# Two-layer fp32 trunk: convolution mixer, gated feed-forwards, spatial gating, layer norms

A Trainium2 kernel in raw Bass, and a series of changes to it. Each change is traced through the code, then its result is given.

The kernel streams 214 weight units through the four slots of `raw`; the scalar engine writes each unit's high part and, except for the units in `BY_DMA`, the vector engine the low part, and fp32 products are formed from such pairs on the tensor engine. `w_hi`, `w_lo` and `w_used` count units that are split and consumed, and `lo_of`, `split_at` and `wait_split` turn a unit number into a count, a slot and a wait. Feed-forward down projections combine block products in PSUM through `add`, whose reads are counted by `c_rd`. Each norm takes means on the vector engine, sums of squares on the scalar engine (`squared`) and roots on GpSimd (`root`), then `second_half` or, in `ffn_down`, `centred` and `normed` write `res`. The last norm (`n == 3`) has its own tail, which splits the last row tile's sum of squares into two halves and keeps its scaled rows in PSUM.

## The inputs

The reference program's inputs, by name, type and shape:

~~~text
x: float32 [1, 512, 1024]
conv_w_in: float32 [1, 1024, 2048]
conv_b_in: float32 [1, 2048]
conv_w_dw: float32 [1, 31, 1024]
conv_b_dw: float32 [1, 1024]
conv_ln_g: float32 [1, 1024]
conv_ln_b: float32 [1, 1024]
conv_w_out: float32 [1, 1024, 1024]
conv_b_out: float32 [1, 1024]
gmlp_w_in: float32 [1, 1024, 2048]
gmlp_b_in: float32 [1, 2048]
gmlp_ln_g: float32 [1, 1024]
gmlp_ln_b: float32 [1, 1024]
gmlp_w_s: float32 [1, 8, 128, 128]
gmlp_b_s: float32 [1, 8, 128]
gmlp_w_out: float32 [1, 1024, 1024]
gmlp_b_out: float32 [1, 1024]
ffn_w_up: float32 [2, 1024, 5632]
ffn_b_up: float32 [2, 5632]
ffn_w_dw: float32 [2, 3, 5632]
ffn_b_dw: float32 [2, 5632]
ffn_w_down: float32 [2, 2816, 1024]
ffn_b_down: float32 [2, 1024]
norm1_g: float32 [2, 1024]
norm1_b: float32 [2, 1024]
norm2_g: float32 [2, 1024]
norm2_b: float32 [2, 1024]
~~~

## The kernel

This version passes the check below. Parts that the changes do not touch are left out, as marked.

~~~python
import concourse.bass as bass
from concourse import mybir
P = 128
D = 1024
SEQ = 512
DEPTH = 2
NT = SEQ // P
KD = D // P
HID = 2816
KH = HID // P
KQ = KH // 2
HALF = 512
TAPS = 31
PAD = TAPS - 1
FTAPS = 3
FPAD = FTAPS - 1
GROUPS = 8
ALPHA = (2.0 * DEPTH) ** 0.25
EPS = 1e-5
UNIT = 1024
LINE = 64
ROW = 2048
U_CONV_IN = 0
U_CONV_OUT = U_CONV_IN + 2 * KD
U_UP0 = U_CONV_OUT + KD
DOWN = 3 * KQ + (KQ + 1) // 2
U_DOWN0 = U_UP0 + 2 * KH
U_GV = U_DOWN0 + DOWN
U_GU = U_GV + KD
U_GOUT = U_GU + KD
U_UP1 = U_GOUT + KD
U_DOWN1 = U_UP1 + 2 * KH
UNITS = U_DOWN1 + DOWN
U_DOWN = (U_DOWN0, U_DOWN1)
U_UP = (U_UP0, U_UP1)
SUMMED = DOWN - KQ
RAW = 4
RING = 4
LEAD = 3
FIRST = 2
SLICE = 2
LAST = 4
FOURTH = DOWN - 3 * KQ
EARLY = (U_UP0, U_GV, U_UP1)
BEFORE_EARLY = (U_UP0 - 1, U_UP1 - 1)
IS_EARLY = [u in BEFORE_EARLY or any(e <= u < e + RING for e in EARLY) for u in range(UNITS)]
IN_RING = [u for u in range(UNITS) if not IS_EARLY[u]]
LATE = UNITS - 4
PE_TAPS = [5, 5, 5, 5, 5, 5, 8] + [20]
GP_TAPS = [9, 9, 9, 9, 9, 9, 6]
LAST_PE = [17, 20]
LAST_GP = [9, 11]
PE_FROM = [TAPS - n for n in PE_TAPS]
DV_TAPS = [TAPS - n - g for n, g in zip(PE_TAPS, GP_TAPS)]
LAST_DV = [TAPS - n - g for n, g in zip(LAST_PE, LAST_GP)]
UNIT_BANKS = 3
PRODS = 4
AT_ONCE = PRODS + 1
ZC_PARTS = [0, 1, 2, 4, 6, KD]
LAST_AT = 11
UNIT_4_AT = 10
POOL_TILES = 2
POOL_LAST = [4, 4, 4, 3]
BY_DMA = range(LEAD + 2, U_CONV_OUT + 2)
HCOLS = SEQ // 2
HALVES = [slice(0, HCOLS), slice(HCOLS, SEQ)]
HT = NT // 2
ROOT_AT = 6
HALF_AT = 2
HQ = SEQ // 2
AHEAD = 4
SUM_DMAS = [6 * len(range(j, KQ, AHEAD)) + (KQ % 2 if j == (KQ - 1) % AHEAD else 0) for j in range(AHEAD)]
GROUP = 2
ROWS_AT = 7
NG = (KQ + GROUP - 1) // GROUP
READS = 12
(R_P1, R_P2, R_P3, R_P7, R_P7L, R_P4) = range(0, READS, 2)
C_CIN_B = 0
C_CDW_W = C_CIN_B + 2 * KD
C_CDW_B = C_CDW_W + KD * TAPS
C_CLN_G = C_CDW_B + KD
C_CLN_B = C_CLN_G + KD
C_GU_B = C_CLN_B + KD
C_FUP_B = C_GU_B + KD
C_FDW_W = C_FUP_B + DEPTH * KH * 2
C_FDW_B = C_FDW_W + DEPTH * KH * 2 * FTAPS
NPAR = C_FDW_B + DEPTH * KH * 2
(R_N1G, R_N1B, R_N2G, R_N2B, R_N3G, R_N3B, R_N4G, R_N4B, R_BO1, R_BO2, R_BO3, R_BO4,
 R_GVB, R_GLG, R_GLB, R_GBS, NROW) = range(17)
def build_trunk(nc, x_tm_d, x_fm_d, weights_d, params_d, rows_d, spatial_d, out_d):
    f32 = mybir.dt.float32
    f32r = mybir.dt.float32r
    ALU = mybir.AluOpType
    ACT = mybir.ActivationFunctionType
    base = (nc.sbuf_base + 63) // 64 * 64
    at = [base]
    def place(name, shape, dt, offset=None):
        size = 4
        for n in shape[1:]:
            size *= n
        if offset is None:
            offset = at[0]
            at[0] += (size + LINE - 1) // LINE * LINE
        return nc.alloc_sbuf_tensor_at(name, shape, dt, offset=offset)
# ... lines 105 to 140 left out
    def slot_of(tile, i):
        return tile[:, i, :, :]
# ... lines 143 to 155 left out
    CW = PAD + SEQ
# ... lines 157 to 181 left out
    uu = place("uu", [P, KD, SEQ], f32, h0 + 20480)
    gvrow = place("gvrow", [P, D], f32, h0 + 36864)
    glg = place("glg", [P, D], f32, h0 + 36864 + 4096)
    glb = place("glb", [P, D], f32, h0 + 36864 + 8192)
    vl = place("vl", [P, NT, D], f32r, h0 + 49152)
    vtm = place("vtm", [P, NT, D], f32, h0 + 65536)
    wsh = place("wsh", [P, GROUPS, P], f32r, h0 + 81920)
    wsl = place("wsl", [P, GROUPS, P], f32r, h0 + 81920 + 4096)
    summed_d = nc.dram_tensor("summed", (DEPTH, SUMMED, P, UNIT), f32, kind="Internal").ap()
    ps = nc.alloc_psum_tensor("ps", [P, 8, 512], f32)
    sem = nc.alloc_semaphore
    raw_in = [sem(f"raw_in{i}") for i in range(RAW)]
    first_in = [sem(f"first_in{i}") for i in range(KD // SLICE)]
    first_hi = sem("first_hi")
# ... lines 196 to 247 left out
    PAD_TAPS = 2 * 2 * FTAPS
# ... lines 249 to 284 left out
    XC = X0 + 2 * KD
    XN = [XC + 2 * NT * (n + 1) for n in range(3)]
    SUMS = (6, 3)
    CT = 7
    FM = (4, 6)
    LAST_BANK = (5, 3)
    OWN_BANK = 2
    ROOTS = 2
    LAST_SCALED, GROW_BANK = (4, 6, 4, 6), 0
    B0 = [0, 0, 4, 4]
    B1 = [4, 4, 0, 0]
    def split_at(u):
        if u in BEFORE_EARLY:
            return bh[:, :], bl[:, :]
        if IS_EARLY[u]:
            q = (u - max(e for e in EARLY if e <= u)) % RING
            return eh[q][:, :], el[q][:, :]
        if u >= LATE:
            k = slice(2 * (u - LATE), 2 * (u - LATE) + 2)
            return xh[:, k, :].rearrange("p k n -> p (k n)"), xl[:, k, :].rearrange("p k n -> p (k n)")
        q = IN_RING.index(u) % RING
        return wh[:, q, :], wl[:, q, :]
    def wait_split(eng, u):
        if u == BEFORE_EARLY[0]:
            eng.wait_ge(conv_c, KD + 1)
        elif u == BEFORE_EARLY[1]:
            eng.wait_ge(v_n, NT)
        elif u == U_GV:
            eng.wait_ge(w_used, U_GV - FOURTH)
        elif u == U_UP1:
            eng.wait_ge(sp, GROUPS)
        elif u >= LATE:
            eng.wait_ge(w_used, U_DOWN1)
        elif not IS_EARLY[u] and IN_RING.index(u) >= RING:
            eng.wait_ge(w_used, IN_RING[IN_RING.index(u) - RING] + 1)
    def products_before(j):
        return sum(GP_TAPS[:j])
    def adds_before(j):
        return sum(GP_TAPS[:j]) - j
    def last_products_before(h):
        return products_before(KD - 1) + sum(LAST_GP[:h])
    def last_adds_before(h):
        return adds_before(KD - 1) + sum(LAST_GP[:h]) - h
    def half_prod(m):
        return prods[:, (adds_before(KD - 1) + m // 2) % PRODS, m % 2 * HCOLS:(m % 2 + 1) * HCOLS]
    def lo_of(u):
        if u in BY_DMA:
            return lo_in[u % RAW], 16 * ((u - BY_DMA[0]) // RAW + 1)
        return w_lo, u + 1 - (len(BY_DMA) if u >= BY_DMA[0] else 0)
    def group(g):
        return slice(g * GROUP, min((g + 1) * GROUP, KQ))
    def products_at(n):
        return B0[n], B0[n] + 2, B1[n], B1[n] + 2, B0[n], B0[n] + 2, B1[n] + 2
    def first_parts(layer, g):
        return layer * 5 * NG + 2 * g
    def later_parts(layer, g):
        return layer * 5 * NG + 2 * NG + 2 * g
    def last_parts(layer, g):
        return layer * 5 * NG + 4 * NG + g
    def loads_of(slot):
        return 0 if slot < FIRST else 16
    def first_raw(layer):
        return U_DOWN[layer] - layer * (DOWN - KH)
# ... lines 348 to 354 left out
    def slice_of(tile, s):
        return tile[:, 0:FIRST, s * SLICE * P:(s + 1) * SLICE * P]
# ... lines 357 to 359 left out
    def _(eng):
        def load(slot, unit):
            eng.dma_start(raw[:, slot, :], source(unit)).then_inc(raw_in[slot], 16)
        def copies(layer, i):
            w1, w2 = weights_d[first_raw(layer) + i], weights_d[first_raw(layer) + KQ + i]
            to = summed_d[layer]
            eng.dma_start(to[i, :, 0:HALF], w1[:, 0:HALF]).then_inc(w_copied[i], 16)
            eng.dma_start(to[KQ + i, :, HALF:UNIT], w2[:, 0:HALF]).then_inc(w_copied[i], 16)
            eng.dma_start(to[KQ + i, :, 0:HALF], w2[:, HALF:UNIT]).then_inc(w_copied[i], 16)
        for k in range(KD):
            if k % SLICE == 0:
                cols = slice(k * P, (k + SLICE) * P)
                eng.dma_start(raw[:, 0:FIRST, cols], weights_d[0:FIRST, :, cols].rearrange("o p n -> p o n")
                              ).then_inc(first_in[k // SLICE], 16)
            eng.dma_start(xraw[:, k, :], x_fm_d[:, k, :]).then_inc(xfm_in[k], 16)
        load(2, 2)
        eng.dma_start(par[:, :], params_d).then_inc(par_in, 16)
        load(3, 3)
        for u in range(RAW, 2 * RAW):
            eng.wait_ge(*lo_of(u - RAW))
            load(u - RAW, u)
            t = u - RAW
            eng.dma_start(res[:, t, :], x_tm_d[t * P:(t + 1) * P, :]).then_inc(xtm_in, 16)
        eng.dma_start(brow[:, :], rows_d[R_BO1:R_BO1 + 1, :].partition_broadcast(P)).then_inc(bo1_in, 16)
        eng.dma_start(grow[:, :], rows_d[R_N1G:R_N1G + 1, :].partition_broadcast(P)).then_inc(norm_in, 16)
        eng.dma_start(brow_n[:, :], rows_d[R_N1B:R_N1B + 1, :].partition_broadcast(P)).then_inc(norm_in, 16)
        for u in range(2 * RAW, UNITS):
            eng.wait_ge(*lo_of(u - RAW))
            for layer in range(DEPTH):
                if u == U_DOWN[layer] + KQ:
                    for j in range(AHEAD):
                        eng.wait_ge(w_sum[j], 16 * SUM_DMAS[j] * (layer + 1))
            load(u % RAW, u)
            for layer in range(DEPTH):
                if 0 <= u - U_UP[layer] < KQ:
                    copies(layer, u - U_UP[layer])
        for t in range(NT):
            eng.wait_ge(x_ok, 3 * NT + t + 1)
            if t < NT - 1:
                eng.dma_start(out_d[t * P:(t + 1) * P, :], res[:, t, :]).then_inc(out_done, 16)
        eng.dma_start(out_d[SEQ - P:SEQ, 0:HALF], res[:, NT - 1, 0:HALF]).then_inc(out_done, 16)
        eng.wait_ge(x_ok, 4 * NT + 1)
        eng.dma_start(out_d[SEQ - P:SEQ, HALF:D], res[:, NT - 1, HALF:D]).then_inc(out_done, 16)
        eng.wait_ge(out_done, 16 * (NT + 1))
    @block.gpsimd
    def _(eng):
        def root(k, t, n):
            eng.wait_ge(eps_ok, k + 1)
            eng.tensor_tensor(rstd[:, t:t + n], veps[:, t:t + n], half_m[:, t:t + n], ALU.pow).then_inc(rstd_ok, 1)
# ... lines 409 to 508 left out
        def fourth_sum(to, i):
            return to[2 * KQ + i // 2, :, second if i % 2 else first]
# ... lines 511 to 531 left out
    def _(eng):
        def his(units):
            for u in units:
                if u < UNITS:
                    wait_split(eng, u)
                    eng.wait_ge(raw_in[u % RAW], loads_of(u % RAW) + u // RAW * 16)
                    eng.activation(split_at(u)[0], raw[:, u % RAW, :], ACT.Copy).then_inc(w_hi, 1)
                    if u in BY_DMA:
                        eng.activation(split_at(u)[1], raw[:, u % RAW, :], ACT.Copy, scale=-1.0).then_inc(w_neg, 1)
        def row(dst, r, s):
            eng.dma_start(dst, rows_d[r:r + 1, :].partition_broadcast(P)).then_inc(s, 16)
        def table_of(func):
            eng.activation(spare[:, :], half_m[:, :], func)
        eng.wait_ge(const_ok, 1)
        def norm_rows(n):
            row(grow[:, :], R_N1G + 2 * n, norm_in)
            row(brow_n[:, :], R_N1B + 2 * n, norm_in)
# ... lines 549 to 686 left out
        def squared(n, t):
            eng.wait_ge(mean_ok, n * NT + t + 1)
            eng.activation(squares[:, :], res[:, t, :], ACT.Square, bias=negm[:, t:t + 1],
                           accum_out=sqs[:, t:t + 1]).then_inc(sq_ok, 1)
        def block_hi(n, t, q):
            eng.wait_ge(xt, 2 * (n * NT + t) + q + 1)
            eng.activation(xh[:, 4 * q:4 * q + 4, t * P:(t + 1) * P],
                           ps[:, B0[n] + 2 * (t % 2) + q, :].rearrange("p (k n) -> p k n", k=4), ACT.Copy).then_inc(x_hi, 1)
        def norm(n):
            for t in range(NT):
                if n < 3 and t > 0:
                    block_hi(n, t - 1, 0)
                squared(n, t)
                if n < 3:
                    if t > 0:
                        block_hi(n, t - 1, 1)
                    if t in (0, 2):
                        his([EARLY[n] + 2 + t // 2])
            if n < 3:
                block_hi(n, NT - 1, 0)
                block_hi(n, NT - 1, 1)
        def ffn_up(layer, u0, bank0):
            first_tap = PAD_TAPS * (layer + 1) + 6 * KH * layer
            slot0 = IN_RING.index(u0 + RING) % RING
            def tile(i, q, ahead):
                pair = i * 2 + q
                done = first_tap + 6 * q
                ahead(2 * q)
                for v, (buf, signal) in enumerate(((gpad, g_in), (vpad, v_in))):
                    eng.wait_ge(w_used, i * 4 + (u0 + 2 * q + v + 1))
                    eng.wait_ge(tap, i * 12 + (done - 3 + 3 * v))
                    c = pair * 2 + (C_FUP_B + 2 * KH * layer + v)
                    eng.activation(buf[:, FPAD:], ps[:, bank0 + 2 * q + v, :], ACT.Identity,
                                   bias=par[:, bass.ds(c, 1)]).then_inc(signal, 1)
                    if v == 0:
                        ahead(2 * q + 1)
                eng.wait_ge(tap, i * 12 + (done + 3))
                eng.activation(gacc[:, :], gacc[:, :], ACT.Silu).then_inc(gs, 1)
                eng.wait_ge(pr, pair + (layer * KH + 1))
                h, f = ((a11h, a11), (a12h, a12))[q]
                eng.activation(h[:, bass.ds(i, 1), :], f[:, bass.ds(i, 1), :], ACT.Copy).then_inc(h_hi, 1)
            for q in range(2):
                tile(0, q, lambda c: his([u0 + c + LEAD] if c else []))
            with eng.Fori(1, KH // 2) as i:
                def ahead(c):
                    slot, part = (slot0 + c + LEAD) % RING, (u0 + c + LEAD) % RAW
                    eng.wait_ge(w_used, i * 4 + (u0 + c + LEAD - RING + 1))
                    eng.wait_ge(raw_in[part], i * 16 + loads_of(part) + 16 * ((u0 + c + LEAD) // RAW))
                    eng.activation(wh[:, slot, :], raw[:, part, :], ACT.Copy).then_inc(w_hi, 1)
                for q in range(2):
                    tile(i, q, ahead)
        def ffn_down(layer, n, u0, rows):
            def hi_of(to, of, g):
                eng.activation(to[:, group(g), :], of[:, group(g), :], ACT.Copy).then_inc(a_hi, 1)
            for i in range(3 * KQ):
                his([u0 + LEAD + i])
                if i == ROWS_AT:
                    rows()
                if i == KQ:
                    eng.wait_ge(c_rd, READS * layer + R_P1 + 2)
                    eng.activation(p16[:, :, :], ps[:, B0[n]:B0[n] + 2, :], ACT.Copy).then_inc(u_ok, 1)
                g, odd = divmod(i - 2, 2)
                if 0 <= g < NG and not odd:
                    eng.wait_ge(w_used, u0 + group(g).stop)
                    if g == 0:
                        eng.wait_ge(a_sum, 2 * KQ * (layer + 1))
                    hi_of(n5h, n5, g)
                    hi_of(s2h, s2, g)
                g, odd = divmod(i - KQ - 2, 2)
                if 0 <= g < NG and not odd:
                    eng.wait_ge(s4_sum, layer * NG + g + 1)
                    hi_of(s4h, s4, g)
# ... lines 759 to 764 left out
            if n == 3:
                eng.wait_ge(norm_in, 32 * 4)
                eng.wait_ge(q_ok, 4 * DEPTH)
                eng.activation(ps[:, GROW_BANK:GROW_BANK + 2, :], grow[:, :].rearrange("p (b n) -> p b n", b=2),
                               ACT.Copy).then_inc(grow_ok, 1)
            his([u0 + 3 * KQ + 3])
            if n == 3:
                his([u0 + 3 * KQ + 4, u0 + 3 * KQ + 5])
            squared(n, 0)
            if n < 3:
                his([u0 + 3 * KQ + 4])
            eng.wait_ge(sq_ok, n * NT + 1)
            squared(n, 1)
            if n < 3:
                his([u0 + 3 * KQ + 5])
                his([U_GV, U_GV + 1])
                block_hi(n, 0, 0)
                block_hi(n, 0, 1)
                his([U_GV + 2, U_GV + 3])
            else:
                t = NT - 1
                eng.wait_ge(sq_ok, n * NT + 2)
                eng.wait_ge(last_v, 1)
                eng.activation(squares[:, HALF:D], res[:, t, HALF:D], ACT.Square, bias=shift, accum_out=sq_half).then_inc(half_sq, 1)
                eng.wait_ge(half_sq, 1)
            squared(n, 2)
            if n < 3:
                block_hi(n, 1, 0)
                block_hi(n, 1, 1)
            if n == 3:
                eng.wait_ge(sq_ok, n * NT + 3)
                eng.wait_ge(c_rd, READS * layer + R_P4 + 2)
                eng.activation(squares[:, 0:HALF], res[:, t, 0:HALF], ACT.Square, bias=shift,
                               accum_out=sqs[:, t:t + 1]).then_inc(sq_ok, 1)
            if n < 3:
                squared(n, 3)
                for t in (2, 3):
                    block_hi(n, t, 0)
                    block_hi(n, t, 1)
        norm(0)
        ffn_up(0, U_UP0, 4)
        def first_rows():
            eng.wait_ge(res_ok, NT)
            row(brow[:, :], R_BO3, bo_in)
            norm_rows(1)
        eng.wait_ge(h_lo, KH)
        ffn_down(0, 1, U_DOWN0, first_rows)
        eng.wait_ge(w_used, U_GV)
        row(gvrow[:, :], R_GVB, gv_in)
        row(glg[:, :], R_GLG, gm_in)
        eng.wait_ge(x_ok, 2 * NT)
        eng.dma_start(wsraw[:, :, :], spatial_d).then_inc(gm_in, 16)
        row(bsrow[:, :, :].rearrange("p g t -> p (g t)"), R_GBS, gm_in)
        norm_rows(2)
        for h in range(2):
            for t in range(NT):
                eng.wait_ge(v_ev, h * NT + t + 1)
                eng.activation(vtm[:, t, h * HALF:(h + 1) * HALF], vtm[:, t, h * HALF:(h + 1) * HALF], ACT.Gelu).then_inc(v_gelu, 1)
                if h == 0:
                    his([U_GV + 4 + t])
            if h == 0:
                row(glb[:, :], R_GLB, gm_in)
                his(range(U_GU, U_GU + LEAD))
        his([U_GU + LEAD])
        eng.wait_ge(ws_m, 1)
        eng.activation(wsh[:, :, :], wsraw[:, :, :], ACT.Copy).then_inc(ws_hi, 1)
        def gelu_u(j):
            eng.wait_ge(w_used, U_GU + j + 1)
            eng.activation(uu[:, j, :], ps[:, 4 + j % 4, :], ACT.Gelu, bias=par[:, C_GU_B + j:C_GU_B + j + 1]).then_inc(u_gelu, 1)
        for j in range(KD - 1):
            gelu_u(j)
            his([U_GU + 4 + j])
            if j < NT:
                eng.wait_ge(v_n, j + 1)
                eng.activation(vh[:, j, :], vtm[:, j, :], ACT.Copy).then_inc(v_hi, 1)
        eng.wait_ge(res_ok, 2 * NT)
        row(brow[:, :], R_BO4, bo_in)
        for g in range(GROUPS):
            eng.wait_ge(us_s, g + 1)
            if g == 0:
                eng.wait_ge(w_used, U_GU + KD)
            eng.activation(xh[:, g, :], uu[:, g, :], ACT.Copy).then_inc(us_hi, 1)
            if g == 0:
                gelu_u(KD - 1)
            if g == 1:
                his([U_GOUT + 3])
            if g % 2 and g >= 3:
                his([U_GOUT + 4 + (g - 3) // 2])
        his(range(U_GOUT + 7, U_UP1 + 2))
        norm(2)
        ffn_up(1, U_UP1, 0)
        eng.wait_ge(h_lo, 2 * KH)
        ffn_down(1, 3, U_DOWN1, lambda: norm_rows(3))
    @block.vector
    def _(eng):
        def los(units):
            for u in units:
                if u < UNITS:
                    wait_split(eng, u)
                    eng.wait_ge(w_hi, u + 1)
                    h, l = split_at(u)
                    eng.tensor_tensor(l, raw[:, u % RAW, :], h.bitcast(f32), ALU.subtract).then_inc(w_lo, 1)
        seq = [0]
        def stat(ins):
# ... lines 869 to 874 left out
        for k in range(KD):
# ... lines 876 to 883 left out
            eng.wait_ge(x_hi, k + 1)
            eng.tensor_tensor(xl[:, k, :], xraw[:, k, :], xh[:, k, :].bitcast(f32), ALU.subtract).then_inc(x_lo, 1)
        eng.wait_ge(par_in, 16)
        n = stat(eng.tensor_copy(dwh[:, :], par[:, C_CDW_W:C_CDW_W + KD * TAPS]))
        eng.wait_ge(st_ok, n)
        eng.tensor_tensor(dwl[:, :], par[:, C_CDW_W:C_CDW_W + KD * TAPS], dwh[:, :].bitcast(f32), ALU.subtract).then_inc(dw_ok, 1)
        los([2])
        def gated_channels(j):
            eng.wait_ge(gate_s, j + 1)
            eng.wait_ge(w_used, 2 * j + 2)
            eng.scalar_tensor_tensor(out=glu[:, j % 2, PAD:CW], in0=ps[:, (2 * j + 1) % UNIT_BANKS, :], scalar=par[:, C_CIN_B + j:C_CIN_B + j + 1],
                                     in1=sig[:, :], op0=ALU.add, op1=ALU.mult).then_inc(glu_s, 1)
        def gated_low(j):
            eng.wait_ge(glu_hi, j + 1)
            eng.tensor_tensor(glul[:, j % 2, PAD:CW], glu[:, j % 2, PAD:CW], gluh[:, j % 2, PAD:CW].bitcast(f32),
                              ALU.subtract).then_inc(glu_lo, 1)
        taps_before = 0
        for j in range(KD - 1):
# ... lines 902 to 1031 left out
        def first_halves(n, u_half):
            eng.wait_ge(w_used, u_half)
            if n == 0:
                eng.wait_ge(res0_ok, 16 * NT)
            for t in range(NT):
                half_sum(n, t, 0)
        def second_half(n, t, u_end):
# ... lines 1039 to 1054 left out
            for c in ((slice(0, HALF), slice(HALF, D)) if last else (slice(0, D),)):
                eng.scalar_tensor_tensor(out=res[:, t, c], in0=scaled[:, c], scalar=rstd[:, t:t + 1], in1=brow_n[:, c],
                                         op0=ALU.mult, op1=ALU.add).then_inc(x_ok, 1)
        def block_lo(n, t):
            for q in range(2):
                eng.wait_ge(x_hi, XC + n * 2 * NT + 2 * t + q + 1)
                eng.tensor_tensor(xl[:, 4 * q:4 * q + 4, t * P:(t + 1) * P],
                                  ps[:, B0[n] + 2 * (t % 2) + q, :].rearrange("p (k n) -> p k n", k=4),
                                  xh[:, 4 * q:4 * q + 4, t * P:(t + 1) * P].bitcast(f32), ALU.subtract).then_inc(x_lo, 1)
        def norm(n, u_end):
            for t in range(NT):
                second_half(n, t, u_end)
                if n < 3 and t in (0, 2):
                    los([EARLY[n] + 2 + t // 2])
            if n < 3:
                block_lo(n, NT - 1)
        def residual(n):
            eng.wait_ge(bo_in, 16 * n)
            for t in range(NT):
                eng.scalar_tensor_tensor(out=res[:, t, :], in0=res[:, t, :], scalar=ALPHA, in1=brow[:, :],
                                         op0=ALU.mult, op1=ALU.add).then_inc(res_ok, 1)
        def ffn_up(layer, u0):
            slot0 = IN_RING.index(u0 + RING) % RING
            first_tap = PAD_TAPS * (layer + 1) + 6 * KH * layer
            eng.wait_ge(x_ok, (2 * layer + 1) * NT)
            eng.memset(gpad[:, 0:FPAD], 0.0).then_inc(tap, PAD_TAPS // 2)
            eng.memset(vpad[:, 0:FPAD], 0.0).then_inc(tap, PAD_TAPS // 2)
            eng.wait_ge(tap, first_tap)
            def tile(i, q, ahead):
                pair = i * 2 + q
                done = first_tap + 6 * q
                ahead(2 * q)
                for v, (buf, sums_v, signal) in enumerate(((gpad, gacc, g_in), (vpad, vacc, v_in))):
                    eng.wait_ge(signal, pair + (layer * KH + 1))
                    cb = pair * 2 + (C_FDW_B + 2 * KH * layer + v)
                    for k in range(FTAPS):
                        cw = pair * (2 * FTAPS) + (C_FDW_W + FTAPS * (2 * KH * layer + v) + FTAPS - 1 - k)
                        off = FPAD - k
                        if k == 0:
                            eng.tensor_scalar(sums_v[:, :], buf[:, off:off + SEQ], par[:, bass.ds(cw, 1)], par[:, bass.ds(cb, 1)],
                                              ALU.mult, ALU.add).then_inc(tap, 1)
                        else:
                            eng.wait_ge(tap, i * 12 + (done + 3 * v + k))
                            eng.scalar_tensor_tensor(out=sums_v[:, :], in0=buf[:, off:off + SEQ], scalar=par[:, bass.ds(cw, 1)],
                                                     in1=sums_v[:, :], op0=ALU.mult, op1=ALU.add).then_inc(tap, 1)
                eng.wait_ge(tap, i * 12 + (done + 6))
                eng.wait_ge(gs, pair + (layer * KH + 1))
                both = made[:, 2:5:2, bass.ds(i, 1), :] if q == 0 else made[:, 5:8:2, bass.ds(i, 1), :]
                eng.tensor_tensor(both.rearrange("p s o n -> p s (o n)"), gacc[:, :].rearrange("p (s n) -> p s n", s=2),
                                  vacc[:, :].rearrange("p (s n) -> p s n", s=2), ALU.mult).then_inc(pr, 1)
                ahead(2 * q + 1)
                eng.wait_ge(h_hi, pair + (layer * KH + 1))
                h, l, f = ((a11h, a11l, a11), (a12h, a12l, a12))[q]
                if q == 1:
                    eng.tensor_tensor(n5[:, bass.ds(i, 1), :], a21[:, bass.ds(i, 1), :], a22[:, bass.ds(i, 1), :],
                                      ALU.subtract).then_inc(a_sum, 1)
                eng.tensor_tensor(l[:, bass.ds(i, 1), :], f[:, bass.ds(i, 1), :], h[:, bass.ds(i, 1), :].bitcast(f32),
                                  ALU.subtract).then_inc(h_lo, 1)
                if q == 1:
                    eng.wait_ge(a_sum, i * 2 + (2 * KQ * layer + 1))
                    eng.tensor_tensor(s2[:, bass.ds(i, 1), :], n5[:, bass.ds(i, 1), :], a11[:, bass.ds(i, 1), :],
                                      ALU.subtract).then_inc(a_sum, 1)
            for q in range(2):
                tile(0, q, lambda c: los([u0 + c + LEAD] if c else []))
            residual(2 * layer + 1)
            with eng.Fori(1, KH // 2) as i:
                def ahead(c):
                    slot, part = (slot0 + c + LEAD) % RING, (u0 + c + LEAD) % RAW
                    eng.wait_ge(w_hi, i * 4 + (u0 + c + LEAD + 1))
                    eng.tensor_tensor(wl[:, slot, :], raw[:, part, :], wh[:, slot, :].bitcast(f32), ALU.subtract).then_inc(w_lo, 1)
                for q in range(2):
                    tile(i, q, ahead)
        def mean_of(n, t):
            eng.tensor_scalar(negm[:, t:t + 1], sums[:, t, 0:1], sums[:, t, 1:2], -1.0 / D, ALU.add, ALU.mult).then_inc(mean_ok, 1)
        def scaled_of(n, t, c):
            if n < 3:
                return scaled[:, c]
            b = LAST_SCALED[t]
            return ps[:, b:b + 2, :].rearrange("p b n -> p (b n)")[:, c]
        def centred(n, t):
            if t == 0:
                eng.wait_ge(norm_in, 32 * (n + 1))
            elif n < 3:
                eng.wait_ge(x_ok, n * NT + t)
            elif t >= 2:
                eng.wait_ge(x_ok, n * NT + t - 1)
            g = grow[:, :]
            if n == 3:
                eng.wait_ge(grow_ok, 1)
                g = ps[:, GROW_BANK:GROW_BANK + 2, :].rearrange("p b n -> p (b n)")
            eng.wait_ge(mean_ok, n * NT + t + 1)
            eng.scalar_tensor_tensor(out=scaled_of(n, t, slice(0, D)), in0=res[:, t, :], scalar=negm[:, t:t + 1], in1=g,
                                     op0=ALU.add, op1=ALU.mult).then_inc(nrm, 1)
        def normed(n, t):
            eng.wait_ge(nrm, n * NT + t + 1)
            eng.wait_ge(rstd_ok, ROOTS + n * NT + t + 1 + (NT if n >= 2 else 0))
            last = n == 3 and t == NT - 1
            for c in ((slice(0, HALF), slice(HALF, D)) if last else (slice(0, D),)):
                eng.scalar_tensor_tensor(out=res[:, t, c], in0=scaled_of(n, t, c), scalar=rstd[:, t:t + 1], in1=brow_n[:, c],
                                         op0=ALU.mult, op1=ALU.add).then_inc(x_ok, 1)
        def ffn_down(layer, n, u0):
            p1, p2, p5, p6, p3, p7, p4 = products_at(n)
            read = READS * layer
            def add(t, h, bank, sign, whole=False):
                part = res[:, t, h * HALF:(h + 1) * HALF]
                eng.scalar_tensor_tensor(out=part, in0=ps[:, bank, :], scalar=sign, in1=part, op0=ALU.mult, op1=ALU.add,
                                         accum_out=sums[:, t, h:h + 1] if whole else None).then_inc(c_rd, 1)
            def shared_sum(t):
                r12, r22 = res[:, t, HALF:D], res[:, NT // 2 + t, HALF:D]
                r21 = res[:, NT // 2 + t, 0:HALF]
                eng.tensor_tensor(r12, r12, p165[t][:, :], ALU.subtract).then_inc(q_add, 1)
                eng.tensor_tensor(r22, r22, p165[t][:, :], ALU.subtract).then_inc(q_add, 1)
                eng.tensor_tensor(r21, r21, p16[:, t, :], ALU.add).then_inc(q_add, 1)
            def lo_of_part(to, of, high, g, at):
                eng.wait_ge(a_hi, at + 1)
                eng.tensor_tensor(to[:, group(g), :], of[:, group(g), :], high[:, group(g), :].bitcast(f32),
                                  ALU.subtract).then_inc(a_lo, 1)
            for i in range(3 * KQ):
                if i == KQ:
                    eng.wait_ge(w_used, u0 + KQ)
                    add(0, 0, p1, 1.0)
                    add(1, 0, p1 + 1, 1.0)
                if i == 3 * KQ - 1:
                    if n == 3:
                        los([u0 + LEAD + i])
                    eng.wait_ge(p3_end, layer + 1)
                    eng.wait_ge(q_add, 6 * (layer + 1))
                    add(0, 1, p3, 1.0, True)
                    add(1, 1, p3 + 1, 1.0, True)
                    eng.wait_ge(c_rd, read + R_P3 + 1)
                    mean_of(n, 0)
                    eng.wait_ge(c_rd, read + R_P3 + 2)
                    mean_of(n, 1)
                if n < 3 or i < 3 * KQ - 1:
                    los([u0 + LEAD + i])
                else:
                    los([u0 + LEAD + i + 1])
                if i == KQ:
                    eng.wait_ge(c_rd, read + R_P1 + 2)
                    add(0, 0, p2, 1.0, True)
                    add(1, 0, p2 + 1, 1.0, True)
                if i == 2 * KQ:
                    eng.wait_ge(w_used, u0 + 2 * KQ)
                    eng.wait_ge(u_ok, layer + 1)
                    for t in range(NT // 2):
                        eng.tensor_tensor(p16[:, t, :], ps[:, p6 + t, :], p16[:, t, :], ALU.add).then_inc(q_ok, 1)
                        eng.wait_ge(q_ok, 4 * layer + 2 * t + 1)
                        eng.tensor_tensor(p165[t][:, :], p16[:, t, :], ps[:, p5 + t, :], ALU.subtract).then_inc(q_ok, 1)
                g, odd = divmod(i - 3, 2)
                if 0 <= g < NG and not odd:
# ... lines 1205 to 1222 left out
                    lo_of_part(a22l, a22, a22h, g, last_parts(layer, g))
            eng.wait_ge(w_used, u0 + 3 * KQ)
            add(2, 1, p7, 1.0, True)
            add(3, 1, p7 + 1, 1.0, True)
            add(2, 0, p7, -1.0)
            add(3, 0, p7 + 1, -1.0)
            if n == 3:
                eng.wait_ge(c_rd, read + R_P7 + 2)
                eng.tensor_scalar(shift, sums[:, NT - 1, 1:2], -1.0 / HALF, None, ALU.mult).then_inc(last_v, 1)
                centred(n, 0)
                los([u0 + 3 * KQ + 4])
                normed(n, 0)
                los([u0 + 3 * KQ + 5])
                centred(n, 1)
                eng.wait_ge(blk, blk_of[n] + 3)
                eng.wait_ge(c_rd, read + R_P7L + 1)
                add(2, 0, p4, 1.0, True)
                eng.wait_ge(c_rd, read + R_P4 + 1)
                mean_of(n, 2)
                eng.wait_ge(half_sq, 1)
                eng.tensor_scalar(eps_half, sq_half, 1.0 / D, EPS, ALU.mult, ALU.add).then_inc(last_v, 1)
                centred(n, 2)
                normed(n, 1)
                normed(n, 2)
                eng.wait_ge(w_used, u0 + DOWN)
                add(3, 0, p4 + 1, 1.0, True)
                eng.wait_ge(c_rd, read + R_P4 + 2)
                mean_of(n, 3)
                eng.wait_ge(mean_ok, n * NT + 4)
                eng.tensor_scalar(gap, shift, negm[:, NT - 1:NT], None, ALU.subtract).then_inc(last_v, 1)
                eng.wait_ge(last_v, 3)
                eng.scalar_tensor_tensor(out=eps_gap, in0=gap, scalar=gap, in1=eps_half, op0=ALU.mult,
                                         op1=ALU.subtract).then_inc(last_v, 1)
                centred(n, 3)
                normed(n, 3)
                return
            los([u0 + 3 * KQ + 3])
            centred(n, 0)
            los([u0 + 3 * KQ + 4])
            normed(n, 0)
            los([u0 + 3 * KQ + 5])
            centred(n, 1)
            normed(n, 1)
            los([U_GV, U_GV + 1])
            block_lo(n, 0)
            los([U_GV + 2])
            eng.wait_ge(blk, blk_of[n] + 3)
            eng.wait_ge(c_rd, read + R_P7L + 1)
            add(2, 0, p4, 1.0, True)
            eng.wait_ge(c_rd, read + R_P4 + 1)
            mean_of(n, 2)
            centred(n, 2)
            los([U_GV + 3])
            block_lo(n, 1)
            normed(n, 2)
            eng.wait_ge(w_used, u0 + DOWN)
            add(3, 0, p4 + 1, 1.0, True)
            eng.wait_ge(c_rd, read + R_P4 + 2)
            mean_of(n, 3)
            centred(n, 3)
            normed(n, 3)
            block_lo(n, 2)
            block_lo(n, 3)
        first_halves(0, U_CONV_OUT + 4)
        norm(0, U_UP0)
        ffn_up(0, U_UP0)
        ffn_down(0, 1, U_DOWN0)
        eng.wait_ge(gv_in, 16)
        for h in range(2):
            for t in range(NT):
                if h == 0 and t < NT - 1:
                    eng.wait_ge(blk, blk_gv + t + 1)
                else:
                    eng.wait_ge(w_used, U_GV + 4 * (h + 1))
                cols = slice(h * HALF, (h + 1) * HALF)
                eng.tensor_tensor(vtm[:, t, cols], ps[:, 4 - 4 * h + t, :], gvrow[:, cols], ALU.add).then_inc(v_ev, 1)
                if h == 0:
                    los([U_GV + 4 + t])
# ... lines 1301 to 1314 left out
        for t in range(NT):
# ... lines 1316 to 1320 left out
            eng.scalar_tensor_tensor(out=vtm[:, t, :], in0=vtm[:, t, :], scalar=rstd[:, t:t + 1], in1=glb[:, :],
                                     op0=ALU.mult, op1=ALU.add).then_inc(v_n, 1)
            los([U_GU + 4 + t])
            eng.wait_ge(v_hi, t + 1)
            eng.tensor_tensor(vl[:, t, :], vtm[:, t, :], vh[:, t, :].bitcast(f32), ALU.subtract).then_inc(v_lo, 1)
            if t == 0:
                eng.wait_ge(ws_hi, 1)
                eng.tensor_tensor(wsl[:, :, :], wsraw[:, :, :], wsh[:, :, :].bitcast(f32), ALU.subtract).then_inc(ws_lo, 1)
        def gated(g):
            eng.wait_ge(sp, g + 1)
            bias = bsrow[:, g:g + 1, :].broadcast_to([P, NT, P])
            s_g = ps[:, g % 4, :].rearrange("p (n t) -> p n t", n=NT)
            eng.tensor_tensor(s_g, s_g, bias, ALU.add).then_inc(sp_b, 1)
            eng.wait_ge(sp_b, g + 1)
            eng.wait_ge(u_gelu, g + 1)
            eng.tensor_tensor(uu[:, g, :], ps[:, g % 4, :], uu[:, g, :], ALU.mult).then_inc(us_s, 1)
        los(range(U_GU + 8, U_GU + 10))
        gated(0)
        gated(1)
        los([U_GU + 10])
        for g in range(GROUPS):
            eng.wait_ge(us_hi, g + 1)
            eng.tensor_tensor(xl[:, g, :], uu[:, g, :], xh[:, g, :].bitcast(f32), ALU.subtract).then_inc(us_lo, 1)
            if g + 2 < GROUPS:
                gated(g + 2)
# ... lines 1346 to 1355 left out
    def _(eng):
        def up(w, bank, cols=slice(0, SEQ), tiles=range(KD)):
            w_h, w_l = w
            for k in tiles:
# ... lines 1360 to 1363 left out
            return mm
        def down(u, c, t, bank, st_h, st_l, k, first, last):
            h, l = split_at(u)
            w_h, w_l = h[:, c * HALF:(c + 1) * HALF], l[:, c * HALF:(c + 1) * HALF]
# ... lines 1368 to 1370 left out
            return eng.matmul(ps[:, bank + t, :], s_l, w_h, start=False, stop=last)
        def down_by_k(u0, n, bank, st_h, st_l, k0, kn, before=None):
            for i in range(n):
                eng.wait_ge(*lo_of(u0 + i))
                for c in range(2):
                    k = k0 + 2 * i + c
                    if before is not None:
                        before(k)
                    for t in range(NT):
                        mm = down(u0 + i, c, t, bank, st_h, st_l, k, k == 0, k == kn - 1)
                mm.then_inc(w_used, 1)
        def down_by_block(u0, n, bank, st_h, st_l, k0, kn, after, before=None):
            for t in range(NT):
                if before is not None:
                    before(t)
                for i in range(n):
                    if t == 0:
                        eng.wait_ge(*lo_of(u0 + i))
                    for c in range(2):
                        k = k0 + 2 * i + c
                        mm = down(u0 + i, c, t, bank, st_h, st_l, k, k == 0, k == kn - 1)
                    if t == NT - 1:
                        mm.then_inc(w_used, 1)
                if t < NT - 1:
                    mm.then_inc(blk, 1)
                after(t)
# ... lines 1397 to 1511 left out
        def after(n):
            def f(t):
                if t > 0 and n < 3:
                    block_fm(n, t - 1)
            return f
        def wait_x(n, t):
            eng.wait_ge(x_lo, XC + n * 2 * NT + 2 * (t + 1))
# ... lines 1519 to 1539 left out
        def ffn(layer, n, u_up, u_down):
# ... lines 1541 to 1621 left out
            for i in range(by_k, KQ):
                mm = fourth(i, (0,))
            mm.then_inc(blk, 1)
            if n < 3:
                block_fm(n, 0)
# ... lines 1627 to 1633 left out
        def last_block(t):
            if t < 2:
                block_fm(1, 2 + t)
        down_by_block(U_GV, 4, 4, xh, xl, 0, KD, last_block, lambda t: wait_x(1, t))
        down_by_k(U_GV + 4, 4, 0, xh, xl, 0, KD)
        def spatial(g):
            if g == 0:
                eng.wait_ge(ws_lo, 1)
                eng.wait_ge(v_lo, NT)
            if g >= 4:
                eng.wait_ge(us_s, g - 3)
            for n in range(NT):
                o = ps[:, g % 4, n * P:(n + 1) * P]
                a, b = vh[:, n, g * P:(g + 1) * P], vl[:, n, g * P:(g + 1) * P]
                eng.matmul(o, a, wsh[:, g, :], start=True, stop=False)
                eng.matmul(o, a, wsl[:, g, :], start=False, stop=False)
                mm = eng.matmul(o, b, wsh[:, g, :], start=False, stop=True)
            mm.then_inc(sp, 1)
        for j in range(KD):
            eng.wait_ge(*lo_of(U_GU + j))
            if j < 4:
                eng.wait_ge(v_ev, j + 1)
            else:
# ... lines 1657 to 1659 left out
                spatial(2 * (j - KD + 2))
                spatial(2 * (j - KD + 2) + 1)
        def gated(k):
            if k == 0:
                eng.wait_ge(u_gelu, KD)
            eng.wait_ge(us_lo, k + 1)
            if k + 4 < GROUPS:
                spatial(k + 4)
        down_by_k(U_GOUT, 4, 4, xh, xl, 0, KD, gated)
        down_by_block(U_GOUT + 4, 4, 0, xh, xl, 0, KD, after(2))
        ffn(1, 3, U_UP1, U_DOWN1)
    block.__exit__(None, None, None)
def kernel(**inputs):
    import numpy as np
# ... lines 1674 to 1676 left out
    def up_units(w):
        return w.reshape(KD, P, -1, P).transpose(2, 1, 0, 3).reshape(-1, P, UNIT)
    def down_units(w):
        return w.reshape(-1, 2, P, 2, HALF).transpose(3, 0, 2, 1, 4).reshape(-1, P, UNIT)
    def interleaved(first, second):
        return np.stack([up_units(first), up_units(second)], 1).reshape(-1, P, UNIT)
# ... lines 1683 to 1690 left out
    def columns(v):
        return v.reshape(-1, P).T
    def pairs(v):
        v = v.reshape(DEPTH, -1, 2, KH, P)
        return v.transpose(4, 0, 3, 2, 1).reshape(P, -1)
# ... lines 1696 to 1715 left out
    args = [nc.dram_tensor(k, v.shape, mybir.dt.from_np(v.dtype), kind="ExternalInput").ap() for k, v in arrays.items()]
    out = nc.dram_tensor("d_out", (SEQ, D), mybir.dt.float32, kind="ExternalOutput").ap()
# ... lines 1718 to 1721 left out
~~~

## The check

Each version is built for the chip and then run in the instruction-level simulator with its race detector on. The run must end, and the outputs must be finite and agree with the reference within bounds. A version can fail by a data race (a PSUM bank conflict among them), a semaphore race, a deadlock, NaN or inf, wrong values, a read of memory that it has not written, or a refusal by the build. The simulator fills memory that was never written with NaN and refuses most reads of bytes that still belong to an earlier tile.

## Change 1, to the kernel above

~~~diff
--- before.py
+++ after.py
@@ -792,7 +792,6 @@
                 block_hi(n, 1, 0)
                 block_hi(n, 1, 1)
             if n == 3:
-                eng.wait_ge(sq_ok, n * NT + 3)
                 eng.wait_ge(c_rd, READS * layer + R_P4 + 2)
                 eng.activation(squares[:, 0:HALF], res[:, t, 0:HALF], ACT.Square, bias=shift,
                                accum_out=sqs[:, t:t + 1]).then_inc(sq_ok, 1)
~~~

The change removes the scalar engine's `sq_ok` wait at `n * NT + 3` before the last half-row `ACT.Square` in `ffn_down`. Two things are to be checked: whether the remaining `c_rd` wait places that write of `squares` after `squared(n, 2)` has finished, and whether the two `sq_ok` increments still reach their waiters only when the matching column of `sqs` is complete.

`squared(n, 2)` writes all of `squares` and `sqs[:, 2:3]`, and makes increment 15 of `sq_ok`. The half-row Square still waits for `READS * layer + R_P4 + 2` = 24 on `c_rd`. `add` raises `c_rd` 12 times per layer, so 24 is `add(3, 0, p4 + 1, 1.0, True)`, which follows `normed(n, 2)` on the vector queue. `normed(n, 2)` waits for `rstd_ok` at 2 + 12 + 3 + 4 = 21 and multiplies by `rstd[:, 2:3]`, a factor that depends on the sum of squares in `sqs[:, 2:3]`.

The kernel above passes the race detector, so an order from `squared(n, 2)` to `normed(n, 2)` exists. The deleted wait guarded only an instruction that starts after `normed(n, 2)`, so it was no part of that order. `c_rd` at 24 therefore implies that `squares` is free.

`sq_ok` goes to 15 with column 2 and to 16 with column 3. The second of these writes starts after the first has finished, so each count still means that its own column is complete. The other half-row sum goes to `sq_half` under `half_sq`.

Verdict: it passes the check.

Result: the version passed the check.

## Change 2, to the kernel above

~~~diff
--- before.py
+++ after.py
@@ -185,8 +185,7 @@
     glb = place("glb", [P, D], f32, h0 + 36864 + 8192)
     vl = place("vl", [P, NT, D], f32r, h0 + 49152)
     vtm = place("vtm", [P, NT, D], f32, h0 + 65536)
-    wsh = place("wsh", [P, GROUPS, P], f32r, h0 + 81920)
-    wsl = place("wsl", [P, GROUPS, P], f32r, h0 + 81920 + 4096)
+    wsp = place("wsp", [P, GROUPS, 2, P], f32r, h0 + 81920)
     summed_d = nc.dram_tensor("summed", (DEPTH, SUMMED, P, UNIT), f32, kind="Internal").ap()
     ps = nc.alloc_psum_tensor("ps", [P, 8, 512], f32)
     sem = nc.alloc_semaphore
@@ -749,6 +748,7 @@
                 if 0 <= g < NG and not odd:
                     eng.wait_ge(w_used, u0 + group(g).stop)
                     if g == 0:
+                        eng.wait_ge(h_lo, KH * (layer + 1))
                         eng.wait_ge(a_sum, 2 * KQ * (layer + 1))
                     hi_of(n5h, n5, g)
                     hi_of(s2h, s2, g)
@@ -807,7 +807,6 @@
             eng.wait_ge(res_ok, NT)
             row(brow[:, :], R_BO3, bo_in)
             norm_rows(1)
-        eng.wait_ge(h_lo, KH)
         ffn_down(0, 1, U_DOWN0, first_rows)
         eng.wait_ge(w_used, U_GV)
         row(gvrow[:, :], R_GVB, gv_in)
@@ -827,7 +826,7 @@
                 his(range(U_GU, U_GU + LEAD))
         his([U_GU + LEAD])
         eng.wait_ge(ws_m, 1)
-        eng.activation(wsh[:, :, :], wsraw[:, :, :], ACT.Copy).then_inc(ws_hi, 1)
+        eng.activation(wsp[:, :, 0, :], wsraw[:, :, :], ACT.Copy).then_inc(ws_hi, 1)
         def gelu_u(j):
             eng.wait_ge(w_used, U_GU + j + 1)
             eng.activation(uu[:, j, :], ps[:, 4 + j % 4, :], ACT.Gelu, bias=par[:, C_GU_B + j:C_GU_B + j + 1]).then_inc(u_gelu, 1)
@@ -853,7 +852,6 @@
         his(range(U_GOUT + 7, U_UP1 + 2))
         norm(2)
         ffn_up(1, U_UP1, 0)
-        eng.wait_ge(h_lo, 2 * KH)
         ffn_down(1, 3, U_DOWN1, lambda: norm_rows(3))
     @block.vector
     def _(eng):
@@ -1097,12 +1095,13 @@
                             eng.wait_ge(tap, i * 12 + (done + 3 * v + k))
                             eng.scalar_tensor_tensor(out=sums_v[:, :], in0=buf[:, off:off + SEQ], scalar=par[:, bass.ds(cw, 1)],
                                                      in1=sums_v[:, :], op0=ALU.mult, op1=ALU.add).then_inc(tap, 1)
+                    if v == 0:
+                        ahead(2 * q + 1)
                 eng.wait_ge(tap, i * 12 + (done + 6))
                 eng.wait_ge(gs, pair + (layer * KH + 1))
                 both = made[:, 2:5:2, bass.ds(i, 1), :] if q == 0 else made[:, 5:8:2, bass.ds(i, 1), :]
                 eng.tensor_tensor(both.rearrange("p s o n -> p s (o n)"), gacc[:, :].rearrange("p (s n) -> p s n", s=2),
                                   vacc[:, :].rearrange("p (s n) -> p s n", s=2), ALU.mult).then_inc(pr, 1)
-                ahead(2 * q + 1)
                 eng.wait_ge(h_hi, pair + (layer * KH + 1))
                 h, l, f = ((a11h, a11l, a11), (a12h, a12l, a12))[q]
                 if q == 1:
@@ -1325,15 +1324,20 @@
             eng.tensor_tensor(vl[:, t, :], vtm[:, t, :], vh[:, t, :].bitcast(f32), ALU.subtract).then_inc(v_lo, 1)
             if t == 0:
                 eng.wait_ge(ws_hi, 1)
-                eng.tensor_tensor(wsl[:, :, :], wsraw[:, :, :], wsh[:, :, :].bitcast(f32), ALU.subtract).then_inc(ws_lo, 1)
+                eng.tensor_tensor(wsp[:, :, 1, :], wsraw[:, :, :], wsp[:, :, 0, :].bitcast(f32), ALU.subtract).then_inc(ws_lo, 1)
         def gated(g):
             eng.wait_ge(sp, g + 1)
             bias = bsrow[:, g:g + 1, :].broadcast_to([P, NT, P])
-            s_g = ps[:, g % 4, :].rearrange("p (n t) -> p n t", n=NT)
-            eng.tensor_tensor(s_g, s_g, bias, ALU.add).then_inc(sp_b, 1)
-            eng.wait_ge(sp_b, g + 1)
+            both = ps[:, 2 * (g % 2):2 * (g % 2) + 2, :].rearrange("p b (h x t) -> p (b h) x t", h=2, x=2)
+            s_g, low = both[:, :, 0, :], both[:, :, 1, :]
+            low_b = vtm[:, 0, g % 2 * SEQ:(g % 2 + 1) * SEQ].rearrange("p (n t) -> p n t", n=NT)
+            eng.tensor_tensor(low_b, low, bias, ALU.add).then_inc(sp_b, 1)
+            eng.wait_ge(sp_b, 2 * g + 1)
+            eng.tensor_tensor(s_g, s_g, low_b, ALU.add).then_inc(sp_b, 1)
+            eng.wait_ge(sp_b, 2 * g + 2)
             eng.wait_ge(u_gelu, g + 1)
-            eng.tensor_tensor(uu[:, g, :], ps[:, g % 4, :], uu[:, g, :], ALU.mult).then_inc(us_s, 1)
+            u_g = uu[:, g, :].rearrange("p (n t) -> p n t", n=NT)
+            eng.tensor_tensor(u_g, s_g, u_g, ALU.mult).then_inc(us_s, 1)
         los(range(U_GU + 8, U_GU + 10))
         gated(0)
         gated(1)
@@ -1640,14 +1644,13 @@
             if g == 0:
                 eng.wait_ge(ws_lo, 1)
                 eng.wait_ge(v_lo, NT)
-            if g >= 4:
-                eng.wait_ge(us_s, g - 3)
+            if g >= 2:
+                eng.wait_ge(us_s, g - 1)
             for n in range(NT):
-                o = ps[:, g % 4, n * P:(n + 1) * P]
+                bank, c = 2 * (g % 2) + n // 2, n % 2 * 2 * P
                 a, b = vh[:, n, g * P:(g + 1) * P], vl[:, n, g * P:(g + 1) * P]
-                eng.matmul(o, a, wsh[:, g, :], start=True, stop=False)
-                eng.matmul(o, a, wsl[:, g, :], start=False, stop=False)
-                mm = eng.matmul(o, b, wsh[:, g, :], start=False, stop=True)
+                eng.matmul(ps[:, bank, c:c + 2 * P], a, wsp[:, g, :, :].rearrange("p x t -> p (x t)"), start=True, stop=False)
+                mm = eng.matmul(ps[:, bank, c:c + P], b, wsp[:, g, 0, :], start=False, stop=True)
             mm.then_inc(sp, 1)
         for j in range(KD):
             eng.wait_ge(*lo_of(U_GU + j))
@@ -1663,8 +1666,8 @@
             if k == 0:
                 eng.wait_ge(u_gelu, KD)
             eng.wait_ge(us_lo, k + 1)
-            if k + 4 < GROUPS:
-                spatial(k + 4)
+            if k > 0 and k + 3 < GROUPS:
+                spatial(k + 3)
         down_by_k(U_GOUT, 4, 4, xh, xl, 0, KD, gated)
         down_by_block(U_GOUT + 4, 4, 0, xh, xl, 0, KD, after(2))
         ffn(1, 3, U_UP1, U_DOWN1)
~~~

The change packs `wsh` and `wsl` into `wsp` so that one wide matmul forms two products in `spatial`, and moves an `h_lo` wait and an `ahead` call. Two things are to be checked: whether `spatial` and `gated` hand over the two bank pairs through `sp` and `us_s` without overlap or deadlock, and whether the moved `ahead` and `h_lo` wait keep every needed order.

`spatial(g)` writes banks `2 * (g % 2) + n // 2`: 0 and 1 for even groups, 2 and 3 for odd ones. Each `n` ends its sum before the next `start=True`, which, by the Trainium skill's PSUM page, clears bits and not data. `gated(g)` waits for `sp` at g + 1 and raises `us_s` on its last PSUM read. Its `low_b` reuses `vtm[:, 0, :]`: that `sp` wait rests on `v_lo` at NT, by which `vtm` has been read, and for g >= 2 on `gated(g - 2)`, the last user of the same half. `spatial(g)` waits for `us_s` at g - 1, which is `gated(g - 2)`, the reader of the same pair.

Groups 0 to 3 leave in the `j` loop and 4 to 7 at k = 1 to 4. At step k, `us_lo` at k + 1 comes behind `gated(k + 1)` on the vector queue, so `us_s` at k + 2 is reachable. `gated(k + 2)` needs a group issued before step k. No circle forms.

The scalar engine calls its `ahead(2 * q + 1)` right after the `v == 0` activation, so the vector engine's earlier call finds its `w_hi`; each unit is split once, in unchanged order. The `h_lo` counts stay 22 and 44 and precede the first `hi_of`; the `his` calls ahead of them keep their own `w_used` and `raw_in` waits.

Verdict: it passes the check.

Result: the version passed the check.

## Change 3, to the kernel above

~~~diff
--- before.py
+++ after.py
@@ -1185,10 +1185,7 @@
                     mean_of(n, 0)
                     eng.wait_ge(c_rd, read + R_P3 + 2)
                     mean_of(n, 1)
-                if n < 3 or i < 3 * KQ - 1:
-                    los([u0 + LEAD + i])
-                else:
-                    los([u0 + LEAD + i + 1])
+                los([u0 + LEAD + i])
                 if i == KQ:
                     eng.wait_ge(c_rd, read + R_P1 + 2)
                     add(0, 0, p2, 1.0, True)
@@ -1226,36 +1223,6 @@
             add(3, 1, p7 + 1, 1.0, True)
             add(2, 0, p7, -1.0)
             add(3, 0, p7 + 1, -1.0)
-            if n == 3:
-                eng.wait_ge(c_rd, read + R_P7 + 2)
-                eng.tensor_scalar(shift, sums[:, NT - 1, 1:2], -1.0 / HALF, None, ALU.mult).then_inc(last_v, 1)
-                centred(n, 0)
-                los([u0 + 3 * KQ + 4])
-                normed(n, 0)
-                los([u0 + 3 * KQ + 5])
-                centred(n, 1)
-                eng.wait_ge(blk, blk_of[n] + 3)
-                eng.wait_ge(c_rd, read + R_P7L + 1)
-                add(2, 0, p4, 1.0, True)
-                eng.wait_ge(c_rd, read + R_P4 + 1)
-                mean_of(n, 2)
-                eng.wait_ge(half_sq, 1)
-                eng.tensor_scalar(eps_half, sq_half, 1.0 / D, EPS, ALU.mult, ALU.add).then_inc(last_v, 1)
-                centred(n, 2)
-                normed(n, 1)
-                normed(n, 2)
-                eng.wait_ge(w_used, u0 + DOWN)
-                add(3, 0, p4 + 1, 1.0, True)
-                eng.wait_ge(c_rd, read + R_P4 + 2)
-                mean_of(n, 3)
-                eng.wait_ge(mean_ok, n * NT + 4)
-                eng.tensor_scalar(gap, shift, negm[:, NT - 1:NT], None, ALU.subtract).then_inc(last_v, 1)
-                eng.wait_ge(last_v, 3)
-                eng.scalar_tensor_tensor(out=eps_gap, in0=gap, scalar=gap, in1=eps_half, op0=ALU.mult,
-                                         op1=ALU.subtract).then_inc(last_v, 1)
-                centred(n, 3)
-                normed(n, 3)
-                return
             los([u0 + 3 * KQ + 3])
             centred(n, 0)
             los([u0 + 3 * KQ + 4])
~~~

The change deletes the vector engine's separate `n == 3` tail in `ffn_down`, so the last layer runs the common tail and the common `los` call. Two things are to be checked: whether `last_v` still reaches the count that the scalar engine awaits, and whether the `los` and `block_lo` calls of the common tail have matching units and `x_hi` increments when `n == 3`.

The printed `last_v` increments, on `shift`, `eps_half`, `gap` and `eps_gap`, stood in the deleted lines, while the scalar engine keeps `eng.wait_ge(last_v, 1)`. Its queue stops there, after `squared(n, 1)`. In the common tail `block_lo(3, 0)` waits for `x_hi` at XC + 25, but `block_hi` runs only for `n < 3` and gives 24 increments past XC. Both places are deadlocks, which show only when nothing else can move.

A third place comes earlier. At i = 32 with u0 = 175, the kept lines under `if i == 3 * KQ - 1:` call `los` on unit 210 when `n == 3`. After the two `mean_of` calls, the new `los([u0 + LEAD + i])` splits unit 210 again. Its low part is `xl[:, 0:2, :]`.

The first call brings `w_lo` to 198, exactly `lo_of(210)` = 210 + 1 - 13, so the matmuls of that unit may read `xl`. The second call rewrites the same bytes. Its waits, `w_used` at 175 and `w_hi` at 211, are already met and say nothing about those matmuls. The read and the second write are unordered.

Verdict: it fails with a data race.

Result: the version failed with a data race.

~~~text
RaceCondition: Single-core race (core 0)
READ(xl_64) without proper synchronization with prior op WRITE(xl_64) which is DVE instruction #1099, but this READ is only synchronized with DVE instructions through #1094.
Prior Instruction I-4564 : DVE TensorTensor wait:S[w_hi]>=211 out=[dt.float32r@xl_64_set:[[4096, 128], [1, 1024]]] in=[dt.float32@raw_60_set+2048:[[4096, 128], [1, 1024]], dt.float32@xh_63_set:[[4096, 128], [1, 1024]]] op=AluOpType.subtract  update:S[w_lo]++1
Current Instruction I-8253 :  PE Matmult out=[dt.float32@ps_set+1024:[[4096, 128], [1, 512]]] in=[dt.float32r@xl_64_set:[[4096, 128], [1, 512]], dt.float32r@parts_77_set+17920:[[22528, 128], [1, 128]]] start_tensor_calc=False stop_tensor_calc=False tile_size=(128, 128) tile_position=(0, 0) 
~~~

## Change 4, on top of change 1

~~~diff
--- before.py
+++ after.py
@@ -783,10 +783,8 @@
                 his([U_GV + 2, U_GV + 3])
             else:
                 t = NT - 1
-                eng.wait_ge(sq_ok, n * NT + 2)
                 eng.wait_ge(last_v, 1)
                 eng.activation(squares[:, HALF:D], res[:, t, HALF:D], ACT.Square, bias=shift, accum_out=sq_half).then_inc(half_sq, 1)
-                eng.wait_ge(half_sq, 1)
             squared(n, 2)
             if n < 3:
                 block_hi(n, 1, 0)
~~~

The change removes the scalar engine's `sq_ok` wait before the half-row `ACT.Square` into `squares[:, HALF:D]`, and the `half_sq` wait after it. Two things are to be checked: whether the write of `squares` by `squared(n, 1)` is still ordered before the half-row write, and whether the half-row write is still ordered before `squared(n, 2)` writes all of `squares`.

`squared(n, 1)` writes all 1024 columns of `squares` and signals its end by `sq_ok` at 14. The half-row Square writes columns 512 to 1023 of the same buffer and now waits only for `last_v` at 1. That increment is the vector engine's `shift`, which needs `sums[:, NT - 1, 1:2]` from the `p7 + 1` bank and waits for `c_rd`. Neither is a result of a Square. The two writes have only their queue order, and the Trainium skill's VectorE page reports stale data between consecutive instructions of one engine without a semaphore, a ScalarE case included. The first write may still run when the second starts: a race on `squares`.

`squared(n, 2)` waits for `mean_ok` at 15, raised by `mean_of(n, 2)`. On the vector queue that stands before `eng.wait_ge(half_sq, 1)`, so the half-row write is not ordered before `squared(n, 2)` either. This second fault lies later in the scalar queue, so the first pair is met first.

The sums go to `sqs[:, 1:2]` and `sq_half`, which are separate columns; the disputed bytes are those of `squares`.

Verdict: it fails with a data race.

Result: the version failed with a data race.

~~~text
RaceCondition: Single-core race (core 0)
WRITE(squares_108) without proper synchronization with prior op WRITE(squares_108) which is Activation instruction #763, but this WRITE is only synchronized with Activation instructions through #762.
Prior Instruction I-2666 : ACT Activation wait:S[mean_ok]>=14 out=[dt.float32@squares_108_set:[[1024, 128], [1, 1024]], dt.float32@sqs_58_set+1:[[4, 128], [1, 1]]] in=[dt.float32@res_65_set+1024:[[4096, 128], [1, 1024]], dt.float32@negm_57_set+1:[[4, 128], [1, 1]], 1, 0] func=ActivationFunctionType.Square  update:S[sq_ok]++1
[cut]
~~~
